# A change to a kernel

A Trainium2 kernel in raw Bass. Each change is traced through the code before it is run; then its result is given, and at the end why.

## The inputs

From the reference program:

~~~python
D_MODEL = 1024
BATCH = 1
SEQ = 128
DEPTH = 1
DEC_BATCH = 1
DEC_SEQ = 512
PAST_LEN = 128
GRID_W = 64
N_HEADS = 8
QK_DIM = 64
V_DIM = 2 * QK_DIM
QK_COLS = N_HEADS * 2 * QK_DIM
V_COLS = N_HEADS * V_DIM
AXIS_DIM = QK_DIM // 2
ROPE_BASE = 10000.0
CONV_W = D_MODEL
CONV_K = 3
N_GROUPS = 4
EXPERTS_PER_GROUP = 4
N_EXPERTS = N_GROUPS * EXPERTS_PER_GROUP
TOP_K = 2
D_EXPERT = 512
Q_BLOCK = 128
IN_COLS = 3 * CONV_W + 2 * QK_COLS + V_COLS + 2 * D_MODEL
EPS = 1e-6
kernel_name = "hybrid_diffusion_conv_diffattn_hmoe_step"
_drawn_inputs = setup_inputs
def setup_inputs(seed: int = 0) -> dict:
    key = jax.random.key(seed)
    ks = jax.random.split(key, 32)
    f32 = jnp.float32
    def nrm(k, shape, scale=1.0):
        return jax.random.normal(k, shape, f32) * scale
    d = D_MODEL
    return {
        "x_prompt": nrm(ks[0], (BATCH, SEQ, d)),
        "x_sample": nrm(ks[1], (DEC_BATCH, DEC_SEQ, d)),
        "cache_k": nrm(ks[2], (DEC_BATCH, DEPTH, PAST_LEN, N_HEADS, 2, QK_DIM)),
        "cache_v": nrm(ks[3], (DEC_BATCH, DEPTH, PAST_LEN, N_HEADS, V_DIM)),
        "c": nrm(ks[4], (DEC_BATCH, d)),
        "c_ctx": nrm(ks[5], (d,)),
        "w_ada": nrm(ks[6], (DEPTH, d, 6 * d), d ** -0.5),
        "b_ada": nrm(ks[7], (DEPTH, 6 * d), 0.02),
        "norm1_g": 1.0 + nrm(ks[8], (DEPTH, d), 0.02),
        "w_in": nrm(ks[9], (DEPTH, d, IN_COLS), d ** -0.5),
        "conv_w": nrm(ks[10], (DEPTH, CONV_K, CONV_W), CONV_K ** -0.5),
        "w_conv_out": nrm(ks[11], (DEPTH, CONV_W, d), CONV_W ** -0.5),
        "q_norm_g": 1.0 + nrm(ks[12], (DEPTH, QK_DIM), 0.02),
        "k_norm_g": 1.0 + nrm(ks[13], (DEPTH, QK_DIM), 0.02),
        "lambda_q1": nrm(ks[14], (DEPTH, QK_DIM), 0.1),
        "lambda_k1": nrm(ks[15], (DEPTH, QK_DIM), 0.1),
        "lambda_q2": nrm(ks[16], (DEPTH, QK_DIM), 0.1),
        "lambda_k2": nrm(ks[17], (DEPTH, QK_DIM), 0.1),
        "subln_g": 1.0 + nrm(ks[18], (DEPTH, V_DIM), 0.02),
        "w_attn_out": nrm(ks[19], (DEPTH, V_COLS, d), V_COLS ** -0.5),
        "w_o": nrm(ks[20], (DEPTH, d, d), d ** -0.5),
        "norm2_g": 1.0 + nrm(ks[21], (DEPTH, d), 0.02),
        "w_grp": nrm(ks[22], (DEPTH, d, N_GROUPS), d ** -0.5),
        "b_grp": nrm(ks[23], (DEPTH, N_GROUPS), 0.01),
        "w_exp": nrm(ks[24], (DEPTH, d, N_EXPERTS), d ** -0.5),
        "b_exp": nrm(ks[25], (DEPTH, N_EXPERTS), 0.01),
        "w1": nrm(ks[26], (DEPTH, N_EXPERTS, d, D_EXPERT), d ** -0.5),
        "w3": nrm(ks[27], (DEPTH, N_EXPERTS, d, D_EXPERT), d ** -0.5),
        "w2": nrm(ks[28], (DEPTH, N_EXPERTS, D_EXPERT, d), D_EXPERT ** -0.5),
    }
def setup_inputs(seed=0):
    import zlib
    import numpy as np
    out = dict(_drawn_inputs(seed))
    spreads = {}
    factors = {'q_norm_g': 6.288,
     'k_norm_g': 2.826,
     'lambda_q1': 8.0,
     'lambda_q2': 4.457,
     'lambda_k2': 3.253,
     'subln_g': 13.319,
     'b_grp': 15.51,
     'b_exp': 14.283,
     'cache_k': 8.0,
     'cache_v': 8.0,
     'norm2_g': 3.943}
    for name, (base, spread) in spreads.items():
        noise = np.random.default_rng([zlib.crc32(name.encode()), seed]).standard_normal(out[name].shape)
        drawn = base * np.exp(spread * noise) if base else spread * noise
        out[name] = __import__('jax').numpy.asarray(drawn.astype(out[name].dtype))
    for name, factor in factors.items():
        out[name] = (out[name] * factor).astype(out[name].dtype)
    return out
~~~

## The kernel

This version passes the check below. Parts that the changes do not touch are left out, as marked.

~~~python
import math
from contextlib import ExitStack
import numpy as np
import concourse.bass as bass
from concourse import mybir
P = 128
D = 1024
N_LAT = 512
N_CTX = 128
T = N_LAT + N_CTX
NT = T // P
CTX = NT - 1
KT = D // P
HEADS = 8
QK = 64
# ... lines 16 to 20 left out
EXPERTS = 16
EGROUPS = 4
FF = 512
SLOTS = 128
SLOT_BITS = 7
CHUNKS = T // SLOTS
CH = 4096
PAIR_ROWS = 1024
PAIRS_ALL = 2 * PAIR_ROWS
W_SLOTS = 4
# ... lines 31 to 41 left out
ROWS = sum(n for _, n in ROW.values())
# ... lines 43 to 86 left out
    last = NT - 1
# ... lines 88 to 99 left out
XG = 4
def last_use(name):
    kind, n = name
# ... lines 103 to 106 left out
    if kind in ("conv", "attn"):
        return INDEX[({"conv": "cv", "attn": "at"}[kind], 4 * n + 3)]
    what, part = divmod(n, 2)
# ... lines 110 to 114 left out
def build(nc, io):
    f32, i32, u32 = mybir.dt.float32, mybir.dt.int32, mybir.dt.uint32
    ALU, ACT, AX = mybir.AluOpType, mybir.ActivationFunctionType, mybir.AxisListType.X
    mult, add, sub = ALU.mult, ALU.add, ALU.subtract
    with ExitStack() as ctx:
        def sb(name, cols, dt=f32, rows=P):
            return ctx.enter_context(nc.sbuf_tensor(name, [rows, cols], dt))
        def sem(name):
            return ctx.enter_context(nc.semaphore(name))
        ring = sb("weight_ring", W_SLOTS * CH)
        x_sb = sb("x", NT * D)
        cols = sb("cols", COLS)
        rows = sb("rows", ROWS)
        mod = sb("mod", 96)
        rwts = sb("router_weights", KT * 20)
        ident = sb("ident", P)
        ones = sb("ones", P)
        tri = sb("tri", P)
        silu_c = sb("silu_c", 16)
# ... lines 134 to 140 stand in the diff
        ropeS = sb("ropeS", 2 * 4 * 64)
        eps = sb("eps", 1)
        neglam = sb("neglam", 8)
        qkstat = sb("qkstat", 2 * 16)
        sm = sb("softmax_stats", 4 * 8)
        ostat = sb("ostat", 2 * NT * HEADS)
# ... lines 147 to 153 stand in the diff
        meta = sb("expert_counts", 48, i32)
        arena = sb("arena", 10240 + 17408)
        Z = 10240
        def at(off, n, rows_=P):
            return arena[0:rows_, off:off + n]
        hT = at(0, KT * T).rearrange("p (k t) -> p k t", k=KT)
        o_tok = at(5120, NT * D).rearrange("p (i n) -> p i n", i=NT)
        qT = at(Z, 2560).rearrange("p (h t) -> p h t", h=GROUP_HEADS)
        kT = at(Z + 2560, 3072).rearrange("p (h t) -> p h t", h=GROUP_HEADS)
        v_sb = at(Z + 5632, 3072).rearrange("p (i n) -> p i n", i=NT + 1)
        prob = [at(Z + 8704 + 1280 * b, 1280).rearrange("p (c k) -> p c k", c=2) for b in range(2)]
        amix = [at(Z + 11264 + 640 * b, 640) for b in range(2)]
        aT = [at(Z + 12544 + 640 * b, 640) for b in range(2)]
        qk_n = [at(Z + 13824 + 512 * b, 512) for b in range(2)]
        qk_s = [at(Z + 14848 + 512 * b, 512) for b in range(2)]
        qk_r = [at(Z + 15872 + 512 * b, 512) for b in range(2)]
# ... lines 170 to 175 stand in the diff
        PADW = T + 4
        t_cc = [at(Z + 10240 + 640 * b, 640) for b in range(2)]
        t_m = [at(Z + 11520 + PADW * b, PADW) for b in range(2)]
        t_cv = [at(Z + 12808 + 642 * b, 642) for b in range(2)]
        gate1 = at(Z + 10240, 2048).rearrange("p (v n) -> p v n", v=2)
        t_gc = at(Z + 14336, 640)
        t_ga = at(Z + 14976, 640)
        t_at = at(Z + 15616, 640)
        t_wo = at(Z + 16256, 512)
        mod2 = at(0, 4096).rearrange("p (s v n) -> p s v n", s=2, v=2)
        h2 = at(Z + 5120, NT * D).rearrange("p (i n) -> p i n", i=NT)
# ... lines 187 to 192 left out
        e_less, e_exp = at(Z + 15392, NT), at(Z + 15397, NT)
        sums = at(Z + 15402, 2 * NT)
        logitT = [at(Z + 15424 + P * b, P, 20) for b in range(2)]
        counts, over, scan, scan2 = at(Z + 15680, 16), at(Z + 15696, 16), at(Z + 15712, 32), at(Z + 15744, 32)
        down = [at(5120, CH), at(Z + 10240, CH)]
        slot_hot = [at(4096 + 512 * b, 2 * SLOTS).rearrange("p (j s) -> p j s", j=2) for b in range(2)]
        pair_hot = [at(4352 + 512 * b, 2 * EXPERTS * CHUNKS).rearrange("p (j e) -> p j e", j=2) for b in range(2)]
        xg = [at(1024 * b, 1024) for b in range(XG)]
        xgT = at(4096, 1024).rearrange("p (k s) -> p k s", k=KT)
# ... lines 202 to 212 stand in the diff
        def col(name):
# ... lines 214 to 220 stand in the diff
            return w[:, 512 * n:512 * (n + 1)].rearrange("(k p) n -> p k n", p=P)
        def up_src(w, e):
            return w[e].rearrange("(k p) n -> p k n", p=P)
        def down_src(e):
            return io["w2"][e].rearrange("(k p) n -> p k n", p=P)
        s_cols, s_rows, s_rope, s_rwts = sem("cols_loaded"), sem("rows_loaded"), sem("rope_loaded"), sem("router_loaded")
        s_x = sem("x_loaded")
        s_kc = [sem(f"cached_k_loaded{g}") for g in range(GROUPS)]
        s_vc = [sem(f"cached_v_loaded{g}") for g in range(GROUPS)]
        s_w = [sem(f"weights_loaded{s}") for s in range(W_SLOTS)]
        s_job = sem("psum_job_done")
        s_emptied = {"dve": sem("emptied_by_dve"), "act": sem("emptied_by_act")}
        s_pool, s_dve, s_act = sem("pool_steps"), sem("dve_steps"), sem("act_steps")
        s_const = sem("constants_made")
        s_silu, s_siluc = sem("silu_act"), sem("silu_c_made")
        s_mod1 = sem("mod1_ready")
        s_xss, s_xsd, s_xrs, s_xn = sem("x_squares"), sem("x_sqrt"), sem("x_rstd"), sem("xn_ready")
        s_lamx, s_lame = sem("lam_sums"), sem("lam_exp")
        s_ropek = sem("rope_tables")
        s_sq, s_ss, s_sd, s_zn, s_m1, s_zr = (sem(n) for n in ("qk_squares", "qk_sums", "qk_sqrt", "qk_normed", "qk_cos_part", "qk_roped"))
        s_nk, s_nv = sem("new_k_stored"), sem("new_v_stored")
        s_tail = sem("first_scores_tail")
        s_scores, s_max, s_exp, s_mix = sem("scores"), sem("maxes"), sem("exps"), sem("mixed_probs")
        s_aTp, s_aT, s_pv, s_o = sem("probs_transposed"), sem("probsT_copied"), sem("pv_done"), sem("o_copied")
        s_oss, s_osd, s_on = sem("o_squares"), sem("o_sqrt"), sem("o_normed")
        s_rowpack, s_rowsT, s_rowsout = sem("rowpack_ready"), sem("rowsT_copied"), sem("rows_stored")
        s_g1rows, s_m2rows, s_g2rows = sem("gate1_rows"), sem("mod2_rows"), sem("gate2_rows")
        s_uT, s_ccp = sem("conv_ready"), sem("cc_ready")
        s_gc, s_ga, s_mixT = sem("gate_conv"), sem("gate_attn"), sem("merged")
        s_x2 = sem("x2_ready")
        s_x2ss, s_x2sum, s_x2sd, s_h2, s_h2out = sem("x2_squares"), sem("x2_sums"), sem("x2_sqrt"), sem("h2_ready"), sem("h2_stored")
        s_rpart = sem("router_bias_parts")
        s_rexp_in, s_rexp, s_mask, s_hot = sem("route_exp_in"), sem("route_exp"), sem("masks_ready"), sem("one_hots_ready")
        s_ramp, s_table, s_pairs, s_meta = sem("ramp_made"), sem("table_summed"), sem("slot_pairs_ready"), sem("meta_ready")
        s_slot = sem("slot_tokens_ready")
# ... lines 256 to 268 stand in the diff
            eng.wait_ge(s_emptied[who], count)
        def job_done(eng, kind, n):
            eng.wait_ge(s_job, INDEX[(kind, n)] + 1)
        def job_psum(kind, n):
            return pair[INDEX[(kind, n)] % PAIRS]
        def more_chunks(eng, body):
            eng.wait_ge(s_meta, 1)
            total = eng.value_load(meta[0:1, 32:33], min_val=0, max_val=EXPERTS * CHUNKS)
# ... lines 277 to 284 left out
        def _(sp):
            sp.dma_start(cols[:, :], io["cols"]).then_inc(s_cols, 16)
            sp.dma_start(rows[:, :], io["rows"].to_broadcast([P, ROWS])).then_inc(s_rows, 16)
# ... lines 288 to 292 left out
            sp.dma_start(x_sb[:, 0:4 * D].rearrange("p (i n) -> p i n", i=4), io["x_sample"].rearrange("(i p) n -> p i n", p=P)).then_inc(s_x, 16)
            sp.dma_start(x_sb[:, 4 * D:], io["x_prompt"]).then_inc(s_x, 16)
            for n in range(1, 4):
                load_chunk(n)
            sp.dma_start(ropet, io["rope"]).then_inc(s_rope, 16)
            sp.dma_start(rwts[:, :], io["w_route"]).then_inc(s_rwts, 16)
# ... lines 299 to 301 left out
            sp.dma_start(rows_dram, rowpackT[:, :]).then_inc(s_rowsout, 16)
            sp.wait_ge(s_rowsout, 16)
# ... lines 304 to 314 left out
                for v in range(2):
                    mod_row(mod2[:, s, v, :], 2 * (s + 1) + v).then_inc(s_m2rows, 16)
            def load_gate_up(e, b):
                for j, w in enumerate((io["w1"], io["w3"])):
                    sp.dma_start(gu_slot[2 * b + j].rearrange("p (k n) -> p k n", k=KT), up_src(w, e)).then_inc(s_wgu[b], 16)
# ... lines 320 to 328 stand in the diff
            load_down(0, 0)
            emptied(sp, INDEX[("wo", 2 * NT - 1)])
            load_down(1, 1)
            sp.wait_ge(s_h2out, 16 * NT)
            for v in range(2):
                mod_row(gate2[:, v, :], 6 + v).then_inc(s_g2rows, 16)
            with sp.Fori(0, (EXPERTS - 2) // 2) as it:
# ... lines 336 to 363 stand in the diff
        def _(pool):
            steps = [0]
            def link(ins):
                steps[0] += 1
                ins.then_inc(s_pool, 1)
                pool.wait_ge(s_pool, steps[0])
            nc.gpsimd.memset(ones[:, :], 1.0).then_inc(s_const, 1)
            link(nc.gpsimd.memset(ident[:, :], 0.0))
            nc.gpsimd.affine_select(out=ident[:, :], in_=ident[:, :], compare_op=ALU.not_equal, fill=1.0, base=0,
                                    pattern=[[-1, P]], channel_multiplier=1).then_inc(s_const, 1)
# ... lines 374 to 379 stand in the diff
                which, i = divmod(zz, NT)
                b = z % 2
                if zz == 0:
                    if g:
                        emptied(pool, INDEX[("kcT", g - 1)])
                        pool.wait_ge(s_pv, 20 * g)
                    pool.dma_start(kc, io["cache_k"][:, GW * g:GW * (g + 1)]).then_inc(s_kc[g], 16)
                    pool.dma_start(v_sb[:, 4, :], io["cache_v"][:, GW * g:GW * (g + 1)]).then_inc(s_vc[g], 16)
# ... lines 388 to 392 left out
                if i == CTX:
# ... lines 394 to 396 left out
                    if which == 1:
                        pool.wait_ge(s_zr, z + 1)
                        pool.dma_start(io["new_k"][:, GW * g:GW * (g + 1)], qk_r[b]).then_inc(s_nk, 16)
                    continue
                src = qk_n[b].rearrange("p (s x a f) -> p s x a f", s=8, x=2, a=2)
                dst = qk_r[b].rearrange("p (s x a f) -> p s x a f", s=8, x=2, a=2)
                sin = ropeS[:, 256 * which + 64 * i:256 * which + 64 * (i + 1)].rearrange("p (x a f) -> p x a f", x=2, a=2)
                nc.gpsimd.tensor_tensor(dst[:, :, :, 0, :], src[:, :, :, 1, :], sin[:, :, 0, :].unsqueeze(1).to_broadcast([P, 8, 2, 16]), mult)
                link(nc.gpsimd.tensor_tensor(dst[:, :, :, 1, :], src[:, :, :, 0, :], sin[:, :, 1, :].unsqueeze(1).to_broadcast([P, 8, 2, 16]), mult))
                pool.wait_ge(s_m1, z + 1 - (z // 5))
# ... lines 407 to 441 stand in the diff
        def _(act):
            A = nc.scalar.activation
            def evict(kind, n, out, in_, func=ACT.Copy):
                job_done(act, kind, n)
                return A(out, in_, func).then_inc(s_emptied["act"], 1)
# ... lines 447 to 451 left out
            A(silu_c[:, :], col("cT"), ACT.Silu).then_inc(s_siluc, 1)
            act.wait_ge(s_x, 32)
            for i in range(NT):
                A(xn[:, i, :], x_sb[:, D * i:D * (i + 1)], ACT.Square, accum_out=stat[:, i:i + 1]).then_inc(s_xss, 1)
            act.wait_ge(s_xss, NT)
            act.wait_ge(s_const, 4)
            A(stat[:, NT:2 * NT], stat[:, 0:NT], ACT.Sqrt, bias=eps[:, :], scale=1.0 / D).then_inc(s_xsd, 1)
            act.wait_ge(s_xrs, 1)
            for i in range(NT):
                A(xn[:, i, :], x_sb[:, D * i:D * (i + 1)], ACT.Copy, scale=stat[:, 2 * NT + i:2 * NT + i + 1]).then_inc(s_xn, 1)
# ... lines 462 to 471 left out
            A(neglam[:, 2:4], neglam[:, 0:2], ACT.Exp).then_inc(s_lame, 1)
            def qk_stats(z):
# ... lines 474 to 477 left out
                A(qk_s[b], job_psum("qk", z)[:, 0:512], ACT.Square).then_inc(s_sq, 1)
                act.wait_ge(s_ss, z + 1)
                A(qkstat[:, 16 * b + 8:16 * b + 16], qkstat[:, 16 * b:16 * b + 8], ACT.Sqrt, bias=eps[:, :], scale=1.0 / QK).then_inc(s_sd, 1)
            def qkT_copy(z):
# ... lines 482 to 484 left out
                if which == 0:
                    dst = qT[:, :, P * i:P * (i + 1)]
                else:
                    off = P * i if i < CTX else KEYS
                    dst = kT[:, :, off:off + P]
                evict("qkT", z, dst, src)
            for g in range(GROUPS):
# ... lines 492 to 508 left out
                act.dma_start(io["new_v"][:, GW * g:GW * (g + 1)], v_sb[:, 5, :]).then_inc(s_nv, 16)
                def probs_T(n):
# ... lines 511 to 515 left out
                    A(aT[n % 2][:, 0:w], psum[:, 3072:3072 + w], ACT.Copy).then_inc(s_aT, 1)
# ... lines 517 to 533 left out
            evict("rowsT", 0, rowpackT[:, :], job_psum("rowsT", 0)[0:64, 0:P])
            act.wait_ge(s_emptied["act"], EMPTIED[INDEX[("rowsT", 0)]][1])
            act.sem_inc(s_rowsT, 1)
            act.wait_ge(s_oss, 1)
            A(ostat[:, 40:80], ostat[:, 0:40], ACT.Sqrt, bias=eps[:, :], scale=1.0 / P).then_inc(s_osd, 1)
            for n in range(KT):
                if n >= 2:
# ... lines 541 to 546 stand in the diff
                A(oT[:, 4 * half:4 * half + 4, P * i:P * (i + 1)], job_psum("oT", j)[:, 0:512].rearrange("p (h t) -> p h t", h=4),
                  ACT.Copy, scale=rowpack[:, 0:1]).then_inc(s_emptied["act"], 1)
            for n in range(KT):
                if n >= 1:
                    emptied(act, INDEX[("cv", n - 1)])
                evict("gc", n, t_gc, job_psum("gc", n)[:, 0:T], ACT.Sigmoid)
# ... lines 553 to 555 left out
            for j in range(2 * NT):
                i, half = divmod(j, 2)
                act.wait_ge(s_x2, j + 1)
                A(h2[:, i, 512 * half:512 * (half + 1)], x_sb[:, D * i + 512 * half:D * i + 512 * (half + 1)], ACT.Square,
                  accum_out=stat[:, j:j + 1]).then_inc(s_x2ss, 1)
                evict("x2T", j, x2T[:, i, 4 * half:4 * half + 4, :], job_psum("x2T", j)[:, 0:512].rearrange("p (k t) -> p k t", k=4))
                if half:
                    act.wait_ge(s_x2sum, i + 1)
                    A(stat[:, 3 * NT + i:3 * NT + i + 1], stat[:, 2 * NT + i:2 * NT + i + 1], ACT.Sqrt, bias=eps[:, :],
                      scale=1.0 / D).then_inc(s_x2sd, 1)
                    evict("logitT", i, logitT[i % 2], job_psum("logitT", i)[0:20, 0:P])
            act.wait_ge(s_h2, NT)
            act.dma_start(h2_dram[P * CTX:P * NT, :], h2[:, CTX, :]).then_inc(s_h2out, 16)
# ... lines 569 to 574 stand in the diff
            def gate(k):
                act.wait_ge(s_gu, k + 1)
                A(sg, psum[:, 1024:1536], ACT.Silu).then_inc(s_sg, 1)
# ... lines 578 to 615 stand in the diff
            V = nc.vector
            steps = [0]
            def link(ins):
                steps[0] += 1
                ins.then_inc(s_dve, 1)
                dve.wait_ge(s_dve, steps[0])
            V.memset(eps[:, :], EPS).then_inc(s_const, 1)
            dve.wait_ge(s_xsd, 1)
            V.reciprocal(stat[:, 2 * NT:3 * NT], stat[:, NT:2 * NT]).then_inc(s_xrs, 1)
            def ada_copy(n):
                job_done(dve, "adaT", n)
                V.tensor_tensor(mod[:, 8 * n:8 * n + 8].rearrange("p (n v) -> p n v", v=2),
                                job_psum("adaT", n)[:, 0:8].rearrange("p (n v) -> p n v", v=2),
                                col("b_ada")[:, 4 * n:4 * n + 4].unsqueeze(2).to_broadcast([P, 4, 2]), add).then_inc(s_emptied["dve"], 1)
# ... lines 630 to 632 left out
            V.scalar_tensor_tensor(out=a1[:, :].rearrange("p (k v) -> p k v", v=2), in0=mod[:, 16:32].rearrange("p (k v) -> p k v", v=2),
                                   scalar=1.0, in1=col("g1").unsqueeze(2).to_broadcast([P, KT, 2]), op0=add, op1=mult).then_inc(s_mod1, 1)
# ... lines 635 to 644 left out
            V.reduce_sum(neglam[:, 0:2], qk_s[0][:, 0:128].rearrange("p (a n) -> p a n", a=2), axis=AX).then_inc(s_lamx, 1)
# ... lines 646 to 662 left out
            def qk_norm(z):
# ... lines 664 to 668 left out
                V.reduce_sum(ss, qk_s[b].rearrange("p (s d) -> p s d", d=QK), axis=AX).then_inc(s_ss, 1)
# ... lines 670 to 683 left out
            for g in range(GROUPS):
# ... lines 685 to 693 left out
                def mix(n):
# ... lines 695 to 702 left out
                    V.scalar_tensor_tensor(out=amix[n % 2][:, 0:w], in0=prob[n % 2][:, 1, 0:w], scalar=st[:, 2:3],
                                           in1=prob[n % 2][:, 0, 0:w], op0=mult, op1=add).then_inc(s_mix, 1)
                for m in range(items + 3):
# ... lines 706 to 708 left out
                    if m < items:
# ... lines 710 to 715 left out
                        V.reduce_max(st[:, 0:2], S2, axis=AX, negate=True).then_inc(s_max, 1)
# ... lines 717 to 734 left out
            V.tensor_tensor(r_bias.rearrange("p (v n) -> p v n", v=2), job_psum("rbias", 0)[:, 0:40].rearrange("p (v n) -> p v n", v=2),
                            row("b_route").unsqueeze(1).to_broadcast([P, 2, 20]), add).then_inc(s_emptied["dve"], 1)
# ... lines 737 to 760 left out
            for n in range(KT):
# ... lines 762 to 766 left out
                V.tensor_tensor(t_m[b][:, N_LAT + 3:T + 3], ps[:, N_LAT:T], t_cc[b][:, N_LAT:T], mult).then_inc(s_emptied["dve"], 1)
# ... lines 768 to 774 left out
                V.tensor_tensor(uT[:, n, N_LAT:T], ps[:, N_LAT:T], t_cv[b][:, N_LAT + 2:T + 2], mult).then_inc(s_emptied["dve"], 1)
            for n in range(KT):
                emptied(dve, INDEX[("gc", n)])
                job_done(dve, "cv", n)
                V.tensor_tensor(mixT[:, n, :], job_psum("cv", n)[:, 0:T], t_gc, mult).then_inc(s_emptied["dve"], 1)
# ... lines 780 to 783 left out
                V.tensor_tensor(t_at, job_psum("at", n)[:, 0:T], t_ga, mult).then_inc(s_emptied["dve"], 1)
                emptied(dve, INDEX[("at", n)])
                V.tensor_tensor(mixT[:, n, :], mixT[:, n, :], t_at, add).then_inc(s_mixT, 1)
# ... lines 787 to 791 left out
            def residual(j):
                i, n = divmod(j, 2)
                if j:
                    dve.wait_ge(s_x2, j)
# ... lines 796 to 799 left out
                xs = x_sb[:, D * i + 512 * n:D * i + 512 * (n + 1)]
                V.tensor_tensor(xs, xs, t_wo, add).then_inc(s_x2, 1)
            def rstd(i):
                return stat[:, 4 * NT + i:4 * NT + i + 1]
            def x2_rstd(i):
                dve.wait_ge(s_x2ss, 2 * i + 2)
                V.tensor_tensor(stat[:, 2 * NT + i:2 * NT + i + 1], stat[:, 2 * i:2 * i + 1], stat[:, 2 * i + 1:2 * i + 2],
                                add).then_inc(s_x2sum, 1)
# ... lines 808 to 813 left out
            def h2_shifted(i):
                V.tensor_tensor(h2[:, i, :], h2[:, i, :], mod2[:, 1, int(i == CTX), :], add).then_inc(s_h2, 1)
# ... lines 816 to 825 left out
            def choose(i):
# ... lines 827 to 832 left out
                V.scalar_tensor_tensor(out=logit, in0=job_psum("route", i)[:, 0:20], scalar=rstd(i), in1=r_bias[:, 20 * v:20 * (v + 1)],
                                       op0=mult, op1=add).then_inc(s_emptied["dve"], 1)
# ... lines 835 to 848 left out
                V.tensor_tensor(tile_both(i), tile_masks(i)[:, 0, :], tile_masks(i)[:, 1, :], add).then_inc(s_mask, 1)
# ... lines 850 to 893 left out
            choose(NT - 1)
            h2_shifted(NT - 1)
            places(NT - 1)
            dve.wait_ge(s_table, NT)
# ... lines 898 to 909 stand in the diff
            link(V.tensor_scalar(over, counts, float(SLOTS), None, ALU.is_gt))
            for c in range(2, CHUNKS):
                link(V.scalar_tensor_tensor(out=over, in0=counts, scalar=float(SLOTS * c), in1=over, op0=ALU.is_gt, op1=add))
            V.memset(scan, 0.0)
            link(V.memset(scan2, 0.0))
            link(V.tensor_copy(scan[:, 16:32], over))
            a, b_ = scan, scan2
            for d in (1, 2, 4, 8):
                link(V.tensor_tensor(b_[:, 16:32], a[:, 16:32], a[:, 16 - d:32 - d], add))
                a, b_ = b_, a
# ... lines 920 to 961 stand in the diff
            def open_job(kind, n):
                j = INDEX[(kind, n)]
                if j >= PAIRS:
                    emptied(pe, j - PAIRS)
# ... lines 966 to 970 left out
            pe.wait_ge(s_const, 4)
# ... lines 972 to 1078 left out
            mm(ps[:, 0:40], ones[:, :], r_part, start=True, stop=True).then_inc(s_job, 1)
# ... lines 1080 to 1089 left out
            for j in range(2 * NT):
                i, half = divmod(j, 2)
# ... lines 1092 to 1110 left out
            def x2_T(j):
                i, half = divmod(j, 2)
                ps = open_job("x2T", j)
                pe.wait_ge(s_x2, j + 1)
# ... lines 1115 to 1165 left out
            mm(ps[:, 0:16], ones[:, :], rt[NT - 1][:, 48:64], start=True, stop=True).then_inc(s_job, 1)
            emptied(pe, INDEX[("count", 0)])
            def tokens_T(k, gathered, value, b):
                pe.wait_ge(gathered, value)
                for t in range(KT):
                    last = tr(psum[:, P * t:P * (t + 1)], xg[b][:, P * t:P * (t + 1)], ident[:, :])
                last.then_inc(s_T, 1)
            def gate_up(k, loaded, value, b):
                pe.wait_ge(s_xgT, k + 1)
                pe.wait_ge(loaded, value)
                for j in range(2):
                    w = gu_slot[2 * b + j].rearrange("p (k n) -> p k n", k=KT)
                    for t in range(KT):
                        last = mm(psum[:, 1024 + 512 * j:1536 + 512 * j], xgT[:, t, :], w[:, t, :], start=(t == 0), stop=(t == KT - 1))
                last.then_inc(s_gu, 1)
            def hidden_T(k):
                pe.wait_ge(s_hh, k + 1)
                for t in range(4):
                    last = tr(psum[:, 2048 + P * t:2048 + P * (t + 1)], hh[:, P * t:P * (t + 1)], ident[:, :])
                last.then_inc(s_HT, 1)
# ... lines 1186 to 1193 stand in the diff
                for half in range(2):
# ... lines 1195 to 1201 stand in the diff
            hidden_T(0)
            gate_up(1, s_wgu[1], 32, 1)
            tokens_T(2, s_xg[2], 16, 2)
            down_proj(0, s_wd[0], 16, 0, first=True)
            hidden_T(1)
            gate_up(2, s_wgu[0], 64, 0)
            tokens_T(3, s_xg[3], 16, 3)
            down_proj(1, s_wd[1], 16, 1)
            hidden_T(2)
            with pe.Fori(0, 3) as it:
                for j in range(4):
                    e, b = 4 * it + 3 + j, (1 + j) % 2
                    gate_up(e, s_wgu[b], it * 64 + 32 * ((3 + j) // 2 + 1), b)
                    tokens_T(e + 1, s_xg[j], it * 16 + 32, j)
                    down_proj(e - 1, s_wd[1 - b], it * 32 + 16 * ((2 + j) // 2 + 1), 1 - b)
                    hidden_T(e)
            gate_up(15, s_wgu[1], 32 * 8, 1)
            down_proj(14, s_wd[0], 16 * 8, 0)
# ... lines 1220 to 1226 stand in the diff
            more_chunks(pe, more)
def rope_tables():
    grid_w, axis = 64, QK // 2
    tok = np.arange(N_LAT)
    pos = np.stack([tok // grid_w, tok % grid_w], axis=1).astype(np.float32)
    inv = (1.0 / (np.float32(10000.0) ** (np.arange(0, axis, 2, dtype=np.float32) / np.float32(axis)))).astype(np.float32)
# ... lines 1233 to 1236 left out
def kernel(**inputs):
# ... lines 1238 to 1248 left out
    rows = np.concatenate([x["q_norm_g"][0], x["k_norm_g"][0], x["lambda_q1"][0], x["lambda_k1"][0], x["lambda_q2"][0], x["lambda_k2"][0],
# ... lines 1250 to 1257 left out
    f32, u32 = mybir.dt.float32, mybir.dt.uint32
    io = {name: nc.dram_tensor("in_" + name, a.shape, f32, kind="ExternalInput").ap() for name, a in arrays.items()}
    outs = {"y_prompt": (N_CTX, D), "y_sample": (N_LAT, D), "new_k": (P, D), "new_v": (P, D)}
    for name, shape in outs.items():
        io[name] = nc.dram_tensor(name, shape, f32, kind="ExternalOutput").ap()
    for name, shape, dt in (("rows_scratch", (64, P), f32), ("h2_scratch", (T, D), f32), ("y_scratch", (PAIRS_ALL, D), f32),
                            ("table_scratch", (SLOTS, EXPERTS * CHUNKS), u32)):
        io[name] = nc.dram_tensor(name, shape, dt, kind="Internal").ap()
# ... lines 1266 to 1269 left out
~~~

## The check

Each version is built for the chip and then run in the instruction-level simulator with its race detector on. The run must end, and the outputs must be finite and agree with the reference within bounds. A version can fail by a data race, a semaphore race, a deadlock, NaN or inf, wrong values, a read of memory that it has not written, or a refusal by the build. The simulator fills memory that was never written with NaN and refuses most reads of bytes that still belong to an earlier tile.

## Change 1, to the kernel above

~~~diff
--- before.py
+++ after.py
@@ -134,7 +134,6 @@
         ada_rows = [sb(f"ada_rows{b}", 512, rows=2) for b in range(2)]
         a1 = sb("scale1_g", 16)
         rowpack = sb("rowpack", 64)
-        rowpackT = sb("rowpackT", P, rows=64)
         stat = sb("stat", 5 * NT)
         chunk_of = sb("chunk_of", 2 * NT, u32)
         ropeC = sb("ropeC", 2 * 4 * 64)
@@ -147,7 +146,12 @@
         ramp = sb("ramp", P, u32)
         idx = sb("slot_tokens", EXPERTS * CHUNKS, u32)
         idxp = sb("slot_pairs", EXPERTS * CHUNKS, u32)
-        idxc = sb("slot_now", 2, u32)
+        idx_lat = ramp[:, 0:EXPERTS * CHUNKS]
+        idx_ctx = sb("slot_rows_ctx", EXPERTS * CHUNKS, u32)
+        is_ctx = ropeC[:, 0:EXPERTS * CHUNKS]
+        w_slot = ropeC[:, 128:128 + EXPERTS + 1]
+        ctx_now = ropeC[:, 160:161]
+        idxc = sb("slot_now", 4, u32)
         unused = sb("unused", 3)
         comb = sb("pair_weights", 2 * NT)
         pair_vals = sb("pair_values", 2 * NT)
@@ -170,6 +174,7 @@
         kc = at(Z + 16896, 512)
         ropet = at(Z + 8704, 512)
         xn = at(5120, NT * D).rearrange("p (i n) -> p i n", i=NT)
+        rowpackT = at(Z, P, 64)
         oT = at(Z, KT * T).rearrange("p (k t) -> p k t", k=KT)
         uT = at(Z + 5120, KT * T).rearrange("p (k t) -> p k t", k=KT)
         mixT = at(5120, KT * T).rearrange("p (k t) -> p k t", k=KT)
@@ -202,11 +207,11 @@
         sg = at(Z, 512)
         hh = at(Z + 512, 512)
         hhT = at(Z + 1024, 512).rearrange("p (k s) -> p k s", k=4)
-        ys = [at(Z + 1536 + 1024 * b, 1024) for b in range(2)]
+        acc = [at(Z + 1536 + 1024 * b, 1024) for b in range(2)]
+        gated = at(Z + 7168, 1024)
         gate2 = at(Z + 5120, 2048).rearrange("p (v n) -> p v n", v=2)
         slot = [ring[:, CH * s:CH * (s + 1)] for s in range(W_SLOTS)]
         gu_slot = [slot[2], slot[3], slot[0], slot[1]]
-        yg = [ring[:, 1024 * j:1024 * (j + 1)] for j in range(2 * NT)]
         psum = ctx.enter_context(nc.psum_tensor("psum", [P, 4096], f32))
         pair = [psum[:, 1024 * j:1024 * (j + 1)] for j in range(PAIRS)]
         table_psum = pair[PAIRS - 1][:, 512:512 + EXPERTS * CHUNKS]
@@ -214,7 +219,8 @@
             return cols[:, COL[name][0]:COL[name][0] + COL[name][1]]
         def row(name):
             return rows[:, ROW[name][0]:ROW[name][0] + ROW[name][1]]
-        rows_dram, h2_dram, y_dram = io["rows_scratch"], io["h2_scratch"], io["y_scratch"]
+        rows_dram, h2_dram = io["rows_scratch"], io["h2_scratch"]
+        w_dram = nc.dram_tensor("w_scratch", (PAIRS_ALL, 1), f32, kind="Internal").ap()
         def chunk_src(name):
             kind, n = name
             w = {"ada": io["w_ada"], "in": io["w_in"], "conv": io["w_conv_out"], "attn": io["w_attn_out"], "o": io["w_o"]}[kind]
@@ -256,13 +262,15 @@
         s_xg = [sem(f"tokens_gathered{b}") for b in range(XG)]
         s_T, s_xgT, s_gu, s_sg, s_hh, s_HT, s_hhT, s_d = (sem(n) for n in (
             "xg_transposed", "xgT_copied", "gate_up_done", "silu_done", "hidden_ready", "hidden_transposed", "hiddenT_copied", "down_done"))
-        s_ydve, s_yact = sem("y_left_copied"), sem("y_right_copied")
+        s_gate, s_prod, s_y = sem("slot_gates_ready"), sem("y_gated"), sem("rows_added")
+        s_wfill = sem("pair_weights_filled")
+        s_comb, s_wout, s_rows_of = sem("pair_weights_ready"), sem("pair_weights_stored"), sem("slot_rows_ready")
+        s_ws = [sem(f"slot_weights_gathered{b}") for b in range(XG)]
+        s_acc, s_put = sem("rows_gathered"), sem("rows_put_back")
         s_wgu = [sem(f"gate_up_loaded{b}") for b in range(2)]
         s_wd = [sem(f"down_loaded{b}") for b in range(2)]
-        s_yst = [sem(f"y_stored{b}") for b in range(2)]
-        s_ofx, s_ofw, s_ofy, s_ofst = sem("more_tokens_gathered"), sem("more_weights_loaded"), sem("more_y_stored"), sem("more_y_confirmed")
-        s_yg = [sem(f"y_gathered{i}") for i in range(NT)]
-        s_out, s_outx = sem("out_ready"), sem("out_stored")
+        s_ofx, s_ofw, s_ofy, s_ofst = sem("more_tokens_gathered"), sem("more_weights_loaded"), sem("more_rows_put"), sem("more_rows_confirmed")
+        s_outx = sem("x2_stored")
         block = ctx.enter_context(nc.Block())
         def emptied(eng, j):
             who, count = EMPTIED[j]
@@ -320,9 +328,13 @@
             def load_down(e, b):
                 sp.dma_start(down[b].rearrange("p (k n) -> p k n", k=4), down_src(e)).then_inc(s_wd[b], 16)
             load_gate_up(0, 0)
-            for i in range(NT - 1):
-                sp.wait_ge(s_h2, i + 1)
-                sp.dma_start(h2_dram[P * i:P * (i + 1), :], h2[:, i, :]).then_inc(s_h2out, 16)
+            for i in range(NT):
+                sp.wait_ge(s_x2, 2 * i + 2)
+                dst = io["y_prompt"] if i == CTX else io["y_sample"][P * i:P * (i + 1), :]
+                sp.dma_start(dst, x_sb[:, D * i:D * (i + 1)]).then_inc(s_outx, 16)
+                if i < CTX:
+                    sp.wait_ge(s_h2, i + 1)
+                    sp.dma_start(h2_dram[P * i:P * (i + 1), :], h2[:, i, :]).then_inc(s_h2out, 16)
             job_done(sp, "wo", 2 * NT - 1)
             load_gate_up(1, 1)
             sp.wait_ge(s_xg[0], 16)
@@ -336,28 +348,20 @@
                 for b in range(2):
                     sp.wait_ge(s_gu, 2 * it + b + 1)
                     load_gate_up(2 * it + b + 2, b)
-                    sp.wait_ge(s_d, 2 * it + b + 1)
+                    sp.wait_ge(s_d, 4 * it + 2 * b + 2)
                     load_down(2 * it + b + 2, b)
             def more(e, c, k):
-                sp.wait_ge(s_d, k + EXPERTS)
+                sp.wait_ge(s_d, k * 2 + 2 * EXPERTS)
                 for j, w in enumerate((io["w1"], io["w3"])):
                     sp.dma_start(gu_slot[j].rearrange("p (k n) -> p k n", k=KT), up_src(w, e)).then_inc(s_ofw, 16)
                 sp.dma_start(down[0].rearrange("p (k n) -> p k n", k=4), down_src(e)).then_inc(s_ofw, 16)
             more_chunks(sp, more)
             job = sp.value_load(meta[0:1, 32:33], min_val=0, max_val=EXPERTS * CHUNKS)
-            for b in range(2):
-                sp.wait_ge(s_yst[b], 16 * EXPERTS // 2)
+            sp.wait_ge(s_outx, 16 * NT)
+            sp.wait_ge(s_put, 32 * EXPERTS)
             with sp.If(job > 0):
                 sp.wait_ge(s_ofst, job)
                 sp.sem_inc(s_ofst, 1)
-            for i in range(NT):
-                for j in range(2):
-                    sp.dma_start(yg[2 * i + j], y_dram[PAIR_ROWS * j + P * i:PAIR_ROWS * j + P * (i + 1), :]).then_inc(s_yg[i], 16)
-            for i in range(NT):
-                sp.wait_ge(s_out, i + 1)
-                dst = io["y_prompt"] if i == CTX else io["y_sample"][P * i:P * (i + 1), :]
-                sp.dma_start(dst, x_sb[:, D * i:D * (i + 1)]).then_inc(s_outx, 16)
-            sp.wait_ge(s_outx, 16 * NT)
             sp.wait_ge(s_nk, 16 * GROUPS)
             sp.wait_ge(s_nv, 16 * GROUPS)
         @block.gpsimd
@@ -374,6 +378,8 @@
             link(nc.gpsimd.memset(tri[:, :], 0.0))
             nc.gpsimd.affine_select(out=tri[:, :], in_=tri[:, :], compare_op=ALU.is_ge, fill=1.0, base=0,
                                     pattern=[[-1, P]], channel_multiplier=1).then_inc(s_const, 1)
+            pool.wait_ge(s_const, 1)
+            pool.dma_start(w_dram.rearrange("(p n) o -> p (n o)", p=P), ones[:, 0:PAIRS_ALL // P]).then_inc(s_wfill, 16)
             nc.gpsimd.iota(ramp[:, :], pattern=[[1, P]], base=0, channel_multiplier=0).then_inc(s_ramp, 1)
             for z in range(2 * NT * GROUPS):
                 g, zz = divmod(z, 2 * NT)
@@ -407,35 +413,60 @@
                 nc.gpsimd.tensor_tensor(qk_r[b], qk_r[b], qk_s[b], add).then_inc(s_zr, 1)
             def gather(b, index, signal):
                 nc.gpsimd.indirect_dma_start(xg[b], None, h2_dram, bass.IndirectOffsetOnAxis(ap=index, axis=0)).then_inc(signal, 16)
-            def scatter(b, index, signal):
-                nc.gpsimd.indirect_dma_start(y_dram, bass.IndirectOffsetOnAxis(ap=index, axis=0), ys[b], None,
+            def gather_weight(column, index, signal):
+                nc.gpsimd.indirect_dma_start(w_slot[:, column:column + 1], None, w_dram, bass.IndirectOffsetOnAxis(ap=index, axis=0),
                                              bounds_check=PAIRS_ALL - 1, oob_is_err=False).then_inc(signal, 16)
+            def take_rows(b, lat, ctx_, signal, landed):
+                nc.gpsimd.indirect_dma_start(acc[b], None, io["y_sample"], bass.IndirectOffsetOnAxis(ap=lat, axis=0),
+                                             bounds_check=N_LAT - 1, oob_is_err=False).then_inc(signal, 16)
+                pool.wait_ge(signal, landed)
+                nc.gpsimd.indirect_dma_start(acc[b], None, io["y_prompt"], bass.IndirectOffsetOnAxis(ap=ctx_, axis=0),
+                                             bounds_check=N_CTX - 1, oob_is_err=False).then_inc(signal, 16)
+            def put_rows(b, lat, ctx_, signal):
+                nc.gpsimd.indirect_dma_start(io["y_sample"], bass.IndirectOffsetOnAxis(ap=lat, axis=0), acc[b], None,
+                                             bounds_check=N_LAT - 1, oob_is_err=False).then_inc(signal, 16)
+                nc.gpsimd.indirect_dma_start(io["y_prompt"], bass.IndirectOffsetOnAxis(ap=ctx_, axis=0), acc[b], None,
+                                             bounds_check=N_CTX - 1, oob_is_err=False).then_inc(signal, 16)
             pool.wait_ge(s_slot, 1)
             pool.wait_ge(s_h2out, 16 * NT)
             for e in range(XG):
                 gather(e, idx[:, e * CHUNKS:e * CHUNKS + 1], s_xg[e])
+            pool.wait_ge(s_wout, 32)
+            for e in range(XG):
+                gather_weight(e, idxp[:, e * CHUNKS:e * CHUNKS + 1], s_ws[e])
+            pool.wait_ge(s_rows_of, 1)
+            pool.wait_ge(s_outx, 16 * NT)
             for e in range(EXPERTS):
+                lat, ctx_ = idx_lat[:, e * CHUNKS:e * CHUNKS + 1], idx_ctx[:, e * CHUNKS:e * CHUNKS + 1]
+                if e:
+                    pool.wait_ge(s_put, 32 * e)
+                take_rows(e % 2, lat, ctx_, s_acc, 32 * e + 16)
                 if e + XG < EXPERTS:
                     pool.wait_ge(s_T, e + 1)
                     gather(e % XG, idx[:, (e + XG) * CHUNKS:(e + XG) * CHUNKS + 1], s_xg[e % XG])
-                pool.wait_ge(s_ydve, e + 1)
-                pool.wait_ge(s_yact, e + 1)
-                scatter(e % 2, idxp[:, e * CHUNKS:e * CHUNKS + 1], s_yst[e % 2])
+                pool.wait_ge(s_y, e + 1)
+                put_rows(e % 2, lat, ctx_, s_put)
+                if e + XG < EXPERTS:
+                    gather_weight(e + XG, idxp[:, (e + XG) * CHUNKS:(e + XG) * CHUNKS + 1], s_ws[e % XG])
             copies = steps[0]
             def more(e, c, k):
                 pool.wait_ge(s_T, k + EXPERTS)
-                pool.wait_ge(s_yst[1], 16 * EXPERTS // 2)
-                nc.gpsimd.tensor_copy(idxc[:, 0:1], idx[:, bass.ds(e * CHUNKS + c, 1)])
-                nc.gpsimd.tensor_copy(idxc[:, 1:2], idxp[:, bass.ds(e * CHUNKS + c, 1)]).then_inc(s_pool, 1)
+                pool.wait_ge(s_put, 32 * EXPERTS)
+                now = bass.ds(e * CHUNKS + c, 1)
+                nc.gpsimd.tensor_copy(idxc[:, 0:1], idx[:, now])
+                nc.gpsimd.tensor_copy(idxc[:, 1:2], idxp[:, now])
+                nc.gpsimd.tensor_copy(idxc[:, 2:3], idx_lat[:, now])
+                nc.gpsimd.tensor_copy(idxc[:, 3:4], idx_ctx[:, now])
+                nc.gpsimd.tensor_copy(ctx_now[:, 0:1], is_ctx[:, now]).then_inc(s_pool, 1)
                 pool.wait_ge(s_pool, k + (copies + 1))
                 nc.gpsimd.tensor_tensor(unused[:, 0:1], ones[:, 0:1], ones[:, 0:1], mult)
                 gather(0, idxc[:, 0:1], s_ofx)
-                pool.wait_ge(s_ydve, k + EXPERTS + 1)
+                gather_weight(EXPERTS, idxc[:, 1:2], s_ofx)
+                take_rows(0, idxc[:, 2:3], idxc[:, 3:4], s_ofx, k * 64 + 48)
+                pool.wait_ge(s_y, k + EXPERTS + 1)
                 nc.gpsimd.tensor_tensor(unused[:, 1:2], ones[:, 0:1], ones[:, 0:1], mult)
-                pool.wait_ge(s_yact, k + EXPERTS + 1)
-                nc.gpsimd.tensor_tensor(unused[:, 2:3], ones[:, 0:1], ones[:, 0:1], mult)
-                scatter(0, idxc[:, 1:2], s_ofy)
-                pool.wait_ge(s_ofy, k * 16 + 16)
+                put_rows(0, idxc[:, 2:3], idxc[:, 3:4], s_ofy)
+                pool.wait_ge(s_ofy, k * 32 + 32)
                 pool.sem_inc(s_ofst, 1)
             more_chunks(pool, more)
         @block.scalar
@@ -541,6 +572,7 @@
                     job_done(act, "cb", n - 2)
                     emptied(act, INDEX[("cx", n - 2)])
                 evict("cc", n, t_cc[n % 2], job_psum("cc", n)[:, 0:T])
+            act.wait_ge(s_rowsout, 16)
             for j in range(2 * NT):
                 i, half = divmod(j, 2)
                 job_done(act, "oT", j)
@@ -569,6 +601,11 @@
             act.wait_ge(s_rexp_in, 1)
             A(g_exp, g_less, ACT.Exp)
             A(e_exp, e_less, ACT.Exp).then_inc(s_rexp, 1)
+            act.wait_ge(s_comb, 1)
+            act.wait_ge(s_wfill, 16)
+            for j in range(2):
+                act.dma_start(w_dram[PAIR_ROWS * j:PAIR_ROWS * j + T, :].rearrange("(i p) o -> p (i o)", p=P),
+                              comb[:, NT * j:NT * (j + 1)], allow_slow_non_contiguous=True).then_inc(s_wout, 16)
             def tokens_T(k):
                 act.wait_ge(s_T, k + 1)
                 A(xgT.rearrange("p k s -> p (k s)"), psum[:, 0:1024], ACT.Copy).then_inc(s_xgT, 1)
@@ -578,38 +615,20 @@
             def hidden_T(k):
                 act.wait_ge(s_HT, k + 1)
                 A(hhT.rearrange("p k s -> p (k s)"), psum[:, 2048:2560], ACT.Copy).then_inc(s_hhT, 1)
-            def y_right(k, b):
-                act.wait_ge(s_d, k + 1)
-                A(ys[b][:, 512:1024], psum[:, 3072:3584], ACT.Copy).then_inc(s_yact, 1)
             tokens_T(0)
             gate(0)
             tokens_T(1)
             hidden_T(0)
-            for e in (1, 2):
+            with act.Fori(1, EXPERTS - 1) as e:
                 gate(e)
                 tokens_T(e + 1)
-                y_right(e - 1, (e - 1) % 2)
                 hidden_T(e)
-            with act.Fori(0, 6) as it:
-                for j in range(2):
-                    e = 2 * it + 3 + j
-                    gate(e)
-                    tokens_T(e + 1)
-                    act.wait_ge(s_yst[j], it * 16 + 16)
-                    y_right(e - 1, j)
-                    hidden_T(e)
-            gate(15)
-            act.wait_ge(s_yst[0], 16 * 7)
-            y_right(14, 0)
-            hidden_T(15)
-            act.wait_ge(s_yst[1], 16 * 7)
-            y_right(15, 1)
-            act.wait_ge(s_yst[0], 16 * 8)
+            gate(EXPERTS - 1)
+            hidden_T(EXPERTS - 1)
             def more(e, c, k):
                 tokens_T(k + EXPERTS)
                 gate(k + EXPERTS)
                 hidden_T(k + EXPERTS)
-                y_right(k + EXPERTS, 0)
             more_chunks(act, more)
         @block.vector
         def _(dve):
@@ -898,12 +917,16 @@
             V.tensor_scalar(idxp[:, :], table_psum, float(PAIRS_ALL), None, add).then_inc(s_pairs, 1)
             dve.wait_ge(s_pairs, 1)
             V.tensor_scalar(idx[:, :], idxp[:, :], PAIR_ROWS - 1, None, ALU.bitwise_and).then_inc(s_slot, 1)
+            link(V.tensor_scalar(idx_lat[:, :], idxp[:, :], PAIRS_ALL + PAIR_ROWS - 1, None, ALU.bitwise_and))
+            V.tensor_scalar(idx_ctx[:, :], idx_lat[:, :], N_LAT, None, ALU.bitwise_xor)
+            dve.wait_ge(s_slot, 1)
+            V.tensor_scalar(is_ctx[:, :], idx[:, :], float(N_LAT), None, ALU.is_ge).then_inc(s_rows_of, 1)
             dve.wait_ge(s_rexp, 1)
             gsum, whole = sums[:, 0:NT], sums[:, NT:2 * NT]
             link(V.reduce_sum(gsum, g_exp.rearrange("p (i n) -> p i n", i=NT), axis=AX))
             link(V.scalar_tensor_tensor(out=whole, in0=e_exp, scalar=1.0, in1=gsum, op0=add, op1=mult))
             link(V.reciprocal(comb[:, 0:NT], whole))
-            link(V.tensor_tensor(comb[:, NT:2 * NT], comb[:, 0:NT], e_exp, mult))
+            V.tensor_tensor(comb[:, NT:2 * NT], comb[:, 0:NT], e_exp, mult).then_inc(s_comb, 1)
             job_done(dve, "count", 0)
             V.tensor_copy(counts, job_psum("count", 0)[:, 0:16]).then_inc(s_emptied["dve"], 1)
             emptied(dve, INDEX[("count", 0)])
@@ -920,42 +943,42 @@
             link(V.tensor_copy(meta[:, 0:16], counts))
             link(V.tensor_copy(meta[:, 16:32], a[:, 15:31]))
             V.tensor_copy(meta[:, 32:33], a[:, 31:32]).then_inc(s_meta, 1)
-            def hidden(k):
+            dve.wait_ge(s_g2rows, 32)
+            link(V.tensor_tensor(gate2[:, 1, :], gate2[:, 1, :], gate2[:, 0, :], sub))
+            dve.wait_ge(s_rows_of, 1)
+            def hidden(k, column):
                 dve.wait_ge(s_sg, k + 1)
-                V.tensor_tensor(hh, psum[:, 1536:2048], sg, mult).then_inc(s_hh, 1)
-            def y_left(k, b):
-                dve.wait_ge(s_d, k + 1)
-                V.tensor_copy(ys[b][:, 0:512], psum[:, 2560:3072]).then_inc(s_ydve, 1)
-            hidden(0)
-            for e in (1, 2):
-                hidden(e)
-                y_left(e - 1, (e - 1) % 2)
-            with dve.Fori(0, 6) as it:
-                for j in range(2):
-                    e = 2 * it + 3 + j
-                    hidden(e)
-                    dve.wait_ge(s_yst[j], it * 16 + 16)
-                    y_left(e - 1, j)
-            hidden(15)
-            dve.wait_ge(s_yst[0], 16 * 7)
-            y_left(14, 0)
-            dve.wait_ge(s_yst[1], 16 * 7)
-            y_left(15, 1)
-            dve.wait_ge(s_yst[0], 16 * 8)
+                V.scalar_tensor_tensor(out=hh, in0=psum[:, 1536:2048], scalar=w_slot[:, column:column + 1], in1=sg,
+                                       op0=mult, op1=mult).then_inc(s_hh, 1)
+            def slot_gates(flag):
+                V.scalar_tensor_tensor(out=gated, in0=gate2[:, 1, :], scalar=flag, in1=gate2[:, 0, :], op0=mult,
+                                       op1=add).then_inc(s_gate, 1)
+            def add_rows(k, b):
+                dve.wait_ge(s_gate, k + 1)
+                for half in range(2):
+                    dve.wait_ge(s_d, k * 2 + (half + 1))
+                    part = gated[:, 512 * half:512 * (half + 1)]
+                    V.tensor_tensor(part, psum[:, 2560 + 512 * half:3072 + 512 * half], part, mult).then_inc(s_prod, 1)
+                    dve.wait_ge(s_prod, k * 2 + (half + 1))
+                    rows_ = acc[b][:, 512 * half:512 * (half + 1)]
+                    last = V.tensor_tensor(rows_, rows_, part, add)
+                last.then_inc(s_y, 1)
+            for e in range(EXPERTS):
+                dve.wait_ge(s_ws[e % XG], 16 * (e // XG + 1))
+                hidden(e, e)
+                if e:
+                    dve.wait_ge(s_acc, 32 * e)
+                    add_rows(e - 1, (e - 1) % 2)
+                    dve.wait_ge(s_y, e)
+                slot_gates(is_ctx[:, e * CHUNKS:e * CHUNKS + 1])
+            dve.wait_ge(s_acc, 32 * EXPERTS)
+            add_rows(EXPERTS - 1, (EXPERTS - 1) % 2)
             def more(e, c, k):
-                hidden(k + EXPERTS)
-                y_left(k + EXPERTS, 0)
+                hidden(k + EXPERTS, EXPERTS)
+                dve.wait_ge(s_y, k + EXPERTS)
+                slot_gates(ctx_now[:, 0:1])
+                add_rows(k + EXPERTS, 0)
             more_chunks(dve, more)
-            dve.wait_ge(s_g2rows, 32)
-            for i in range(NT):
-                v = int(i == CTX)
-                dve.wait_ge(s_yg[i], 32)
-                y1, y2 = yg[2 * i], yg[2 * i + 1]
-                link(V.tensor_scalar(y1, y1, comb[:, i:i + 1], None, mult))
-                link(V.scalar_tensor_tensor(out=y1, in0=y2, scalar=comb[:, NT + i:NT + i + 1], in1=y1, op0=mult, op1=add))
-                link(V.tensor_tensor(y1, y1, gate2[:, v, :], mult))
-                xs = x_sb[:, D * i:D * (i + 1)]
-                V.tensor_tensor(xs, xs, y1, add).then_inc(s_out, 1)
         @block.tensor
         def _(pe):
             mm, tr = nc.tensor.matmul, nc.tensor.transpose
@@ -1186,8 +1209,7 @@
             def down_proj(k, loaded, value, b, first=False):
                 pe.wait_ge(s_hhT, k + 1)
                 if not first:
-                    pe.wait_ge(s_ydve, k)
-                    pe.wait_ge(s_yact, k)
+                    pe.wait_ge(s_prod, k * 2)
                 if loaded is not None:
                     pe.wait_ge(loaded, value)
                 w = down[b].rearrange("p (k n) -> p k n", k=4)
@@ -1195,7 +1217,7 @@
                     for t in range(4):
                         last = mm(psum[:, 2560 + 512 * half:3072 + 512 * half], hhT[:, t, :], w[:, t, 512 * half:512 * (half + 1)],
                                   start=(t == 0), stop=(t == 3))
-                last.then_inc(s_d, 1)
+                    last.then_inc(s_d, 1)
             tokens_T(0, s_xg[0], 16, 0)
             gate_up(0, s_wgu[0], 32, 0)
             tokens_T(1, s_xg[1], 16, 1)
@@ -1220,7 +1242,7 @@
             hidden_T(15)
             down_proj(15, s_wd[1], 16 * 8, 1)
             def more(e, c, k):
-                tokens_T(k + EXPERTS, s_ofx, (k + 1) * 16, 0)
+                tokens_T(k + EXPERTS, s_ofx, (k + 1) * 64, 0)
                 gate_up(k + EXPERTS, s_ofw, (k + 1) * 48, 0)
                 hidden_T(k + EXPERTS)
                 down_proj(k + EXPERTS, None, 0, 0)
~~~

### Trace

1. Hunks in order.
- `rowpackT` moves from its own buffer to arena `at(Z, P, 64)`.
- `idx_lat` aliases `ramp[:, 0:80]`. `is_ctx`, `w_slot` and `ctx_now` alias `ropeC` columns 0:80, 128:145 and 160. `idx_ctx` is new and `idxc` grows to 4.
- `ys` becomes `acc`, `gated` appears at Z+7168, `yg` goes.
- `w_dram` (2048, 1) replaces `y_dram`. The semaphore list changes.
- SP stores x2 into the outputs early, counts `s_d` by two, and drops the final y loads and stores.
- Pool adds a fill DMA, weight gathers, row gathers and row scatters.
- ACT waits on `s_rowsout`, stores `comb`, loses `y_right`, and loops over 1..14.
- DVE computes the indices, folds the weight into `hh`, and adds gated rows to `acc`.
- PE increments `s_d` per half and waits on `s_prod`. The overflow wait is 64 per job.

2. Space. 128 words leave with `rowpackT`; 80 + 2 arrive. That is 512 bytes less and 328 more, so the partition shrinks. Semaphores: 10 leave (`s_ydve`, `s_yact`, two `s_yst`, five `s_yg`, `s_out`) and 13 come. The net is three.

3. Does `rowpackT` overlay live data? It covers Z..Z+128 on 64 partitions, inside `qT`. ACT evicts it after its group loop, whose last exps need the last scores, so PE has finished reading `qT`. The next printed writer of Z is ACT's `oT` eviction, and `act.wait_ge(s_rowsout, 16)` now precedes that loop. SP itself waits on `s_rowsout` right after the store. Lines 299 to 301 are left out, so what SP does just before the store is not visible, nor are the DVE scratch outputs in 737 to 760.

4. Index arithmetic. A real slot holds pair `1024*j + token`; an empty one holds 2048.
- `idx_lat = idxp & 3071`: the token for a real slot, 2048 for an empty one.
- `idx_ctx = idx_lat ^ 512`: token 512..639 gives 0..127, token 0..511 gives 512..1023, empty gives 2560.
- With bounds 511 and 127 each real slot hits exactly one output and an empty slot hits none.
- `is_ctx` is 1.0 when `idx >= 512`; an empty slot has `idx` 0.
- RAW: `idx_lat` is linked, `idx` is waited by `s_slot`, `idx_ctx` precedes the increment of `s_rows_of` on the in-order DVE queue.

A token occurs once per expert chunk if its two experts differ, so no destination row repeats inside one scatter.

5. Aliases. The printed `ramp` writer is iota. Its use for the one-hots lies in omitted DVE lines before `places(NT - 1)`, ahead of the new write. The rope work that would read `ropeC` ended before attention; its exact lines are omitted. Columns 0:80, 128:145 and 160 do not overlap.

6. Are skipped rows NaN? For an empty slot `w_slot` keeps an old rope value and `acc` keeps arena bytes. `acc` covers Z+1536..Z+3584, inside `oT` (Z..Z+5120), written on all 128 partitions. `w_slot` sits in the filled rope table. Both are finite, and such rows are never scattered.

7. `gated` is Z+7168..8192, inside `h2`; `gate2` is Z+5120..7168. DVE waits `s_g2rows` 32. SP issues those loads after `s_h2out` 80, which is all five stores. So the h2 reads have ended. The difference `gate2[1] - gate2[0]` is linked before `slot_gates` reads it.

8. x2 stores. SP waits `s_x2` 2, 4, 6, 8, 10 and stores tile i. The h2 stores keep their waits. Nothing printed writes `x_sb` afterwards, since the old final loop is removed. Pool waits `s_outx` 80, the full count of five DMAs, before the first `take_rows`.

9. Pool and DVE loop by hand.
- e = 0: the latent gather runs, wait `s_acc` 16, context gather to 32. Gather 4 runs after `s_T` 1. Pool then waits `s_y` 1. DVE does `hidden(0)`, `slot_gates(0)`, `hidden(1)` with weights 1 prefetched, waits `s_acc` 32, and `add_rows(0)` gives `s_y` 1. Scatters bring `s_put` to 32.
- e = 7: wait `s_put` 224, so expert 6's rows have landed before being read again. The gathers end at `s_acc` 256. DVE's iteration 8 waits `s_ws[0]` 48: weights 8 were issued in Pool's iteration 4, after `s_y` 5.
- e = 15: `s_acc` reaches 512, `add_rows(15, 1)` gives `s_y` 16, `s_put` reaches 512.

No cycle: `add_rows(e - 1)` needs `down_proj(e - 1)`, which follows `gate_up(e)` on PE and waits `s_prod` 2(e-1), supplied in DVE's iteration e-1.

10. PSUM. Half 0 is bank 5 (2560..3072) and half 1 bank 6. DVE reads bank 5 at `s_d` 2k+1 while PE writes bank 6. The next `down_proj` waits for `s_prod` 2k, two products per earlier job. `hh` takes one PSUM input and one SBUF input with an fp32 pointer scalar, which is legal. SP's `4 * it + 2 * b + 2` is 2e + 2 for e = 2it + b.

11. ACT without `y_right`. `gate(e)` overwrites `sg` only after `gate_up(e)`, which follows `hidden_T(e - 1)` and hence `s_hh` e. `hhT` is rewritten after `s_HT`, issued behind `down_proj(e - 1)`. With expert 0 handled before it, the loop 1..14 plus 15 covers every expert. The removed `s_yst` waits guarded `ys`; `s_put` now guards `acc`.

12. Overflow jobs. `s_ofx` receives gather, weight and latent rows, 48 in all; the wait `k * 64 + 48` needs all three whole. The context gather makes 64, PE's value, so DVE's `hidden`, `slot_gates` and `add_rows` come after all of them. `s_ofy` is 32 per job, waited before the next one. `idxc` and `ctx_now` are rewritten after `s_y` and `s_ofy` of the previous job. One increment covers five Pool copies, and the wait on the last covers the earlier ones, each core taking its share in order.

13. Weights in DRAM. The fill is `s_wfill` 16. ACT waits it and `s_comb`, then writes two blocks, and Pool waits `s_wout` 32. ACT's wait on `s_comb` needs, of ACT's own signals, `s_rexp`, evictions and other signals before it, all of which ACT signalled earlier, so it does not block itself.

14. The new `pool.wait_ge(s_const, 1)`. `s_const` is incremented by Pool for `ones`, `ident`, `tri`, and by DVE for `eps`. Can the `eps` increment meet value 1 while `ones` is unfinished? The value alone would allow it. But before this line Pool has waited on `s_pool` 2, completion of the `tri` memset, with `ones` earlier on the same queue. The Trainium skill's GPSIMD reference says completion needs all eight cores and each core goes on only after its own share, so `ones` is complete and its increment made. The wait is already met by an ordered increment, and the bytes are safe. A strict checker that looks only at who may deliver the first increment could still complain.

15. Weighing. No data race, cycle or wrong index appears in the printed lines. The riskiest new access is the read-modify-write of `y_sample` and `y_prompt` rows, closed by `pool.wait_ge(s_put, 32 * e)` after `s_outx` 80. The residual doubts are the mixed `s_const` wait of step 14 and the omitted users of Z before `oT`. The forecast is a pass, with a semaphore race as the likeliest alternative.

Verdict before the run: it passes the check (chance of passing: 66 in 100).

### Result

The version passed the check.

## Why change 1 passed

A near version failed with a data race:

~~~text
RaceCondition: Single-core race (core 0)
WRITE(arena) without proper synchronization with prior op WRITE(arena) that updates rows_gathered to 16, but this WRITE only waited on rows_gathered >= 0. Both are SDMA packets (numbered per (queue, engine) ring, over the whole run, in the order their producers registered them): prior is packets on SWDGE queue 0 (qPoolDynamic) engines 0,1,2,3,4,5,6,7,8,9,10,11,12,13,14,15 (#14 on engine 0); current is packets on SWDGE queue 0 (qPoolDynamic) engines 0,1,2,3,4,5,6,7,8,9,10,11,12,13,14,15 (#15 on engine 0): same ring (engine 0), but no packet from #14 up to (not including) #15 carries DMB or WB,  [cut]
[cut]
~~~

From that version to this one (the hunks that bear on the fault; 3 others are left out):

~~~diff
--- before.py
+++ after.py
@@ -414,7 +417,8 @@
                 nc.gpsimd.indirect_dma_start(w_slot[:, column:column + 1], None, w_dram, bass.IndirectOffsetOnAxis(ap=index, axis=0),
                                              bounds_check=PAIRS_ALL - 1, oob_is_err=False).then_inc(signal, 16)
-            def take_rows(b, lat, ctx_, signal):
+            def take_rows(b, lat, ctx_, signal, landed):
                 nc.gpsimd.indirect_dma_start(acc[b], None, io["y_sample"], bass.IndirectOffsetOnAxis(ap=lat, axis=0),
                                              bounds_check=N_LAT - 1, oob_is_err=False).then_inc(signal, 16)
+                pool.wait_ge(signal, landed)
                 nc.gpsimd.indirect_dma_start(acc[b], None, io["y_prompt"], bass.IndirectOffsetOnAxis(ap=ctx_, axis=0),
                                              bounds_check=N_CTX - 1, oob_is_err=False).then_inc(signal, 16)
@@ -437,5 +441,5 @@
                 if e:
                     pool.wait_ge(s_put, 32 * e)
-                take_rows(e % 2, lat, ctx_, s_acc)
+                take_rows(e % 2, lat, ctx_, s_acc, 32 * e + 16)
                 if e + XG < EXPERTS:
                     pool.wait_ge(s_T, e + 1)
@@ -459,5 +463,5 @@
                 gather(0, idxc[:, 0:1], s_ofx)
                 gather_weight(EXPERTS, idxc[:, 1:2], s_ofx)
-                take_rows(0, idxc[:, 2:3], idxc[:, 3:4], s_ofx)
+                take_rows(0, idxc[:, 2:3], idxc[:, 3:4], s_ofx, k * 64 + 48)
                 pool.wait_ge(s_y, k + EXPERTS + 1)
                 nc.gpsimd.tensor_tensor(unused[:, 1:2], ones[:, 0:1], ones[:, 0:1], mult)
~~~

The likeliest break is inside `take_rows`: two indirect gathers name the same `acc[b]`, one from `io["y_sample"]`, one from `io["y_prompt"]`. Between them stands `pool.wait_ge(signal, landed)`. For expert e, `landed` is `32 * e + 16`: earlier experts gave 32 each, so the value requires the latent gather's full 16. In an overflow job it is `k * 64 + 48`: token, weight and latent gathers, 16 each.

The near version lacks that wait. Its message names this pair: a WRITE(arena) that raises `rows_gathered` to 16, then a WRITE(arena) that waited only on `>= 0`, packets #14 and #15 of one ring. That is `take_rows` for e = 0. The rule is in the message and in the Trainium skill's DMA page: placing two DMAs on one queue or engine does not order them; the completion semaphore does.

By index the gathers fill disjoint rows: `idx_lat` below 512 goes with `idx_ctx` of 512 or more, and the reverse. The near race is therefore likely one of declared extents; its effect on a chip is not run. Three other hunks between the two versions are left out, so what else differs is not visible; the printed message concerns only `arena` and `rows_gathered`. The fill of `w_dram` in this version likely gives every row of the table a value before a gather names the whole tensor.

Then `pool.wait_ge(s_put, 32 * e)` orders each scatter before the next read of the output rows.

The trace in hindsight. Step 9 walked the deciding place, "the latent gather runs, wait `s_acc` 16, context gather to 32", and step 12 recounted 48 and 64. Neither says that both gathers write `acc[b]` and that the wait orders those writes; step 15 ranks the output read-modify-write as riskiest instead. One sentence of step 5 is false: the rope work did not end before attention. Pool's rope loop runs over all groups, and for each group after the first it waits `s_pv` at `20 * g`, so rope work of later groups follows attention work of earlier ones. The conclusion of the step stands, since the new writes to `ropeC` come after the group loops. Steps 3 and 5 rest on left-out lines, as they say; step 4's value 2048 for an empty slot and step 6's full rope table rest on left-out lines too. The run settles, for the checker, the doubt of step 14 about the mixed `s_const` increments and the doubt of step 3 about users of Z before `oT`.

To carry over. When a change makes two indirect DMAs fill one buffer in turn, look for a wait on the first one's full count before the second is issued, even on one queue and even where bounds checks make their rows disjoint.
